# A change to a kernel

A Trainium2 kernel in raw Bass. Each change is traced through the code before it is run; then its result is given, and at the end why.

## The inputs

From the reference program:

~~~python
D_MODEL = 1024
BATCH = 1
SEQ = 256
DEPTH = 2
N_A = DEPTH // 2
N_B = DEPTH - N_A
GLA_HEADS = 4
GLA_QK = D_MODEL // 2
GLA_V = D_MODEL
GLA_HEAD_K = GLA_QK // GLA_HEADS
GLA_HEAD_V = GLA_V // GLA_HEADS
GATE_RANK = 16
GATE_TAU = 16.0
GLA_CHUNK = 64
GLA_IN = 2 * GLA_QK + 2 * GLA_V + GATE_RANK
SB_HEADS = 16
SB_HEAD_DIM = D_MODEL // SB_HEADS
BLOCK_Q = 128
D_FF = 4 * D_MODEL
DEEPNORM_ALPHA = (2.0 * DEPTH) ** 0.25
DEEPNORM_BETA = (8.0 * DEPTH) ** -0.25
LN_EPS = 1e-5
RMS_EPS = 1e-6
HEAD_DIM = 64
N_FOX_HEADS = D_MODEL // (2 * HEAD_DIM)
N_RET_HEADS = D_MODEL // (2 * HEAD_DIM)
FOX_WIDTH = N_FOX_HEADS * HEAD_DIM
RET_WIDTH = N_RET_HEADS * HEAD_DIM
MIX_WIDTH = FOX_WIDTH + RET_WIDTH
D_FF_2 = -(-8 * D_MODEL // (3 * 128)) * 128
CONV_WIDTH = 3
PLE_DIM = 256
Q_BLOCK = 128
RET_CHUNK = 128
ROPE_BASE = 10000.0
NORM_EPS = 1e-6
GN_EPS = 1e-5
IN_SIZES = (FOX_WIDTH, FOX_WIDTH, FOX_WIDTH, N_FOX_HEADS, RET_WIDTH, RET_WIDTH, RET_WIDTH, RET_WIDTH)
def setup_inputs(seed=0):
    out = dict(first_inputs(seed))
    for name, value in second_inputs(seed + 1).items():
        if name != "x":
            out[name + "_2"] = value
    return out
def setup_inputs(seed=0):
    import zlib
    import numpy as np
    out = dict(_drawn_inputs(seed))
    spreads = {}
    factors = {'gla_b_a': 4.48,
     'gla_norm_g': 8.0,
     'forget_bias_2': 25.52,
     'conv_b_2': 8.0,
     'ple_norm_w_2': 5.037}
    for name, (base, spread) in spreads.items():
        noise = np.random.default_rng([zlib.crc32(name.encode()), seed]).standard_normal(out[name].shape)
        drawn = base * np.exp(spread * noise) if base else spread * noise
        out[name] = __import__('jax').numpy.asarray(drawn.astype(out[name].dtype))
    for name, factor in factors.items():
        out[name] = (out[name] * factor).astype(out[name].dtype)
    return out
~~~

## The kernel

This version passes the check below. Parts that the changes do not touch are left out, as marked.

~~~python
import concourse.bass as bass
from concourse import mybir
from contextlib import ExitStack
import numpy as np
S = 256
D = 1024
NT = D // 128
FF = 4096
FF2 = 2816
DEPTH = 2
CW = 2048
N_UP = FF // 256
# ... lines 13 to 15 left out
LN_EPS, RMS_EPS = 1e-5, 1e-6
GN_EPS = LN_EPS
GLA_H, SB_H, FOX_H, RET_H = 4, 16, 8, 8
GLA_SCALE = 128 ** -0.5
C_GLA_IN = 0
C_GLA_O = C_GLA_IN + 12
C_MLP = [C_GLA_O + 4, 0]
C_SB_IN = C_MLP[0] + 2 * N_UP
C_SB_O = C_SB_IN + 12
C_MLP[1] = C_SB_O + 4
C_B2 = C_MLP[1] + 2 * N_UP
PER_B2 = 14 + 4 + 3 * N_FF + 1 + 4
C_IN = [C_B2 + PER_B2 * n for n in range(DEPTH)]
# ... lines 29 to 32 left out
C_END = [C_GATE[1] + j for j in (0, 1, 3, 4)]
N_CHUNKS = C_B2 + PER_B2 * DEPTH
RAW, SPLIT = 6, 3
AHEAD = 2
FREE = dict(gla_in=0, mlp0=12, sb_in=12 + N_UP, mlp1=24 + N_UP, in0=24 + 2 * N_UP, in1=38 + 2 * N_UP)
ZERO = dict(ffn0=0, ffn1=1)
H_OF = {1: 0, 7: 4, 11: 6}
# ... lines 40 to 44 left out
def build_program(nc, xT, xtok, lnp, wstream, wa1, wa2, wf, fbias, pT, params, consts, decay, fin, out):
# ... lines 46 to 48 left out
    with ctx:
        def sb(name, shape, dt=f32):
            return ctx.enter_context(nc.sbuf_tensor(name, shape, dt))
        def sem(name):
            return ctx.enter_context(nc.semaphore(name))
# ... lines 54 to 60 left out
        sq = sb("sq", [128, NT, S])
        qT = sb("qT", [128, NT, S])
        kT = sb("kT", [128, NT, S])
        v = sb("v", [128, 2, D])
        gT = sb("gT", [128, NT, S])
        hhi = sb("hhi", [128, 3, 2, S], f32r)
        hlo = sb("hlo", [128, 3, 2, S], f32r)
        misc = sb("misc", [128, 3072])
# ... lines 69 to 85 left out
        ident, blk, tri, neg = (const(n, 128) for n in ("ident", "blk", "tri", "neg"))
        ones = const("ones", 128)
# ... lines 88 to 96 left out
        yf, sqf, qf, kf, gf, hf = (flat(t) for t in (y, sq, qT, kT, gT, hT))
        wa2_sb = sqf[:, 1536:2048]
        rs = misc[:, 2048:3072]
# ... lines 100 to 104 left out
        def pair(t, j):
            return t[:, 2 * j:2 * j + 2, :]
        def two(ap):
            return ap.rearrange("p (t s) -> p t s", t=2)
        acc = ctx.enter_context(nc.psum_tensor("acc", [128, NT, S], f32))
        ring = ctx.enter_context(nc.psum_tensor("ring", [128, 4, 512], f32))
        def bank(i):
            return ring[:, i, :]
        def acc_bank(i):
            return acc[:, 2 * i:2 * i + 2, :].rearrange("p t s -> p (t s)")
# ... lines 115 to 118 left out
        chunk_used = sem("chunk_used")
        gemm_free = sem("gemm_free")
        v_half = sem("v_half")
# ... lines 122 to 129 left out
        xh_made, x_made, h_made = sem("xh_made"), sem("x_made"), sem("h_made")
        y_made, mean_done, yc_made = sem("y_made"), sem("mean_done"), sem("yc_made")
        sq_made, var_done, rs_made = (sem(n) for n in ("sq_made", "var_done", "rs_made"))
        up_half, half_cross, half_sum, half_sq, half_hid = (sem("last_" + n) for n in ("up", "cross", "sum", "sq", "hi"))
# ... lines 134 to 148 left out
        ln_acc, ln_mean, ln_rs, ln_h, ln_T = (sem("ln_" + n) for n in ("acc", "mean", "rs", "h", "T"))
        dve_own, act_own, pool_own = sem("dve_own"), sem("act_own"), sem("pool_own")
        (a1_done, a1_copied, gate_done, g_ln, g_cum, g_exp, g_kend, g_dec, g_attd, g_attc, g_attm, g_ktd, g_ktc,
         g_ud, g_st, g_od, g_sq, g_var, g_rs) = (sem("gla_" + n) for n in (
# ... lines 153 to 162 left out
        r_swap, r_rdy, r_s, r_m, r_o, r_vs, r_vc, r_sq, r_var, r_rs = (
            sem("ret_" + n) for n in ("swap", "rdy", "s", "m", "o", "vs", "vc", "sq", "var", "rs"))
        def tok(t, half):
# ... lines 166 to 170 left out
        def acc_crossed():
            return acc[:, 2:6, :].rearrange("p (b h) s -> p b h s", h=2)[:, :, 1, :]
        def acc_main():
            return acc[:, 2:6, :].rearrange("p (b h) s -> p b h s", h=2)[:, :, 0, :]
        def second_part(n):
            return acc_bank(0) if n == 3 else acc_bank(1)
        def four(ap):
            return ap.rearrange("p (f s) -> p f s", f=4)
        def x_part(x, t, half):
            return x[:, 4 * half:4 * half + 4, t * 128:t * 128 + 128]
        def piece(q):
# ... lines 182 to 187 stand in the diff
            return acc_bank(2 + h % 2) if h // 2 % 2 else bank(2 + h % 2)
        class Own:
            def __init__(self, eng, s):
                self.eng, self.s, self.n = eng, s, 0
            def mark(self, ins):
                self.n += 1
                ins.then_inc(self.s, 1)
                return self.n
            def need(self, n):
                self.eng.wait_ge(self.s, n)
            def sync(self, ins):
                self.need(self.mark(ins))
        block = ctx.enter_context(nc.Block())
        @block.sync
        def _(sp):
# ... lines 203 to 215 left out
            for made, n, t, e in ((out_made, 2, 0, 0), (out_made, 3, 0, 1), (out_scaled, 1, 1, 0), (out_made, 4, 1, 1)):
                sp.wait_ge(made, n)
                sp.dma_start(out[:, t, e * 512:e * 512 + 512], yf[:, tok(t, e)]).then_inc(out_in, 16)
# ... lines 219 to 223 left out
        def split_hi(act, c, m=0, per=RAW):
            if c >= N_CHUNKS:
                return
            act.wait_ge(raw_in[c % RAW], m * (16 * per // RAW) + 16 * (c // RAW + 1))
            if c >= SPLIT:
                act.wait_ge(chunk_used, m * per + (c - SPLIT + 1))
            act.copy(whi[:, c % SPLIT, :], raw[:, c % RAW, :]).then_inc(hi_made, 1)
        def split_lo(dve, c, m=0, per=RAW):
            if c >= N_CHUNKS:
                return
            dve.wait_ge(hi_made, m * per + (c + 1))
            if c >= SPLIT:
                dve.wait_ge(chunk_used, m * per + (c - SPLIT + 1))
            dve.tensor_tensor(wlo[:, c % SPLIT, :], raw[:, c % RAW, :], whi[:, c % SPLIT, :].bitcast(f32),
                              ALU.subtract).then_inc(lo_made, 1)
        @block.tensor
        def _(pe):
# ... lines 241 to 244 left out
            def gemm(c, b, x_need=None, m=0, between=None):
# ... lines 246 to 248 left out
                if x_need is not None:
                    for k in range(NT):
                        if k % 2 == 0:
                            pe.wait_ge(x_made, 4 * x_need + k // 2 + 1)
                        for t in range(2):
                            w = slice(k * 256 + t * 128, k * 256 + t * 128 + 128)
# ... lines 255 to 258 left out
                for t in range(2):
                    if t and between is not None:
                        between()
                    for k in range(NT):
# ... lines 263 to 269 stand in the diff
                for t in ts:
                    at = slice(t * 128, t * 128 + 128)
                    in_two = X is not None and t == 1 and second == 0
                    if X is not None:
# ... lines 274 to 279 stand in the diff
                        if in_two and i == 2:
                            pe.wait_ge(x_made, 4 * X + 3)
                        kk, w = 4 * second + i, slice(i * 512, i * 512 + 512)
                        mm = three(bank(b + t), xhi[:, kk, at], xlo[:, kk, at], wh[:, w], wl[:, w], kk == 0, kk == NT - 1,
                                   skip_group_check=True)
                    if second and t == 0:
                        mm.then_inc(v_half, 1)
                if 1 in ts:
                    mm.then_inc(chunk_used, 1)
# ... lines 289 to 310 left out
            def wide_gemm(c, b, x_need=None, mc=0, between=None, by_halves=False):
# ... lines 312 to 329 left out
                for k, t in [(k, t) for k in range(NT) for t in range(2)]:
                    if k % 2 == 0 and t == 0:
                        pe.wait_ge(x_made, 4 * x_need + k // 2 + 1)
# ... lines 333 to 338 left out
            def wide_half(c, X, t):
                at = slice(t * 128, t * 128 + 128)
                if t == 0:
                    pe.wait_ge(lo_made, c + 1)
                wh, wl = whi[:, c % SPLIT, :], wlo[:, c % SPLIT, :]
                for k in range(NT):
                    if t == 1 and k == 0:
                        pe.wait_ge(first_lo, {2: 1, 5: 3}[X])
                    elif k % 4 == (2 if t == 1 and k < 4 else 0):
                        pe.wait_ge(x_made, 4 * X + 2 * t + k // 4 + 1)
                    for f in range(2):
                        w, o = slice(k * 256 + f * 128, k * 256 + f * 128 + 128), two(bank(f))
                        pe.matmul(o[:, 0, at], wl[:, w], xhi[:, k, at], start=t == 0 and k == 0, stop=False,
                                  skip_group_check=True)
                        mm = pe.matmul(o[:, :, at], wh[:, w], xs[:, k, :, at], start=False, stop=k == NT - 1,
                                       skip_group_check=True)
                if t == 1:
                    mm.then_inc(chunk_used, 1)
            def query_half(t, ks):
                c, X, at = C_IN[0], 6, slice(t * 128, t * 128 + 128)
# ... lines 359 to 374 left out
            def rows_half(n, c, t, half, l1, l2, first, last, ks=range(2)):
                o, wh, wl = ln_bank(n, t, half), whi[:, c % SPLIT, :], wlo[:, c % SPLIT, :]
                for k in range(2):
                    w = slice(k * D + half * 512, k * D + half * 512 + 512)
                    at = slice(t * 128, t * 128 + 128)
# ... lines 380 to 386 left out
            def turn(n, t, src):
                for half in range(2):
                    in_two = t == 1 and half == 0
                    pe.wait_ge(*((first_h, n + 1) if in_two else (ln_h, 4 * n + 2 * t + half + 1)))
                    for f in range(4):
# ... lines 392 to 394 left out
                        at = t * D + half * 512 + f * 128
# ... lines 396 to 414 left out
            def rows_end(n, c0, X, early):
# ... lines 416 to 419 left out
                end = last_two(n, (c0 + 2, *x_of(2)), (c0 + 3, *x_of(3)), hf, early)
                next(end)
                pe.wait_ge(lo_made, c0 + 4)
# ... lines 423 to 429 stand in the diff
                    for t in range(2):
                        if j == 0 and t == 1:
                            before_second()
                        for half in range(2):
# ... lines 434 to 439 stand in the diff
                order = ([(k, t) for tq in range(0, NT, 4) for k in range(2) for t in range(tq, tq + 4)] if last else
                         [(k, t) for k in range(2) for t in range(NT)])
                for k, t in order:
                    w = slice(k * D + t * 128, k * D + t * 128 + 128)
                    mm = three(acc[:, t, :], whi[:, c % SPLIT, w], wlo[:, c % SPLIT, w], hhi[:, s, k, :],
# ... lines 445 to 448 left out
            def squares_sum(n, o):
                pe.wait_ge(sq_summed, n + 1)
                pe.matmul(o, ones, sq[:, 0, :], start=True, stop=True).then_inc(var_done, 1)
# ... lines 452 to 462 left out
            def product_by_rows(c0, X, before_high, after_first):
                for j in range(4):
# ... lines 465 to 467 left out
                    for half in range(2):
                        if j == 0 and half and before_high is not None:
                            pe.wait_ge(*before_high)
                        for k in range(2):
                            for t in range(4 * half, 4 * half + 4):
                                w = slice(k * D + t * 128, k * D + t * 128 + 128)
                                mm = three(bank(t // 2)[:, (t % 2) * 256:(t % 2) * 256 + 256], whi[:, c % SPLIT, w],
                                           wlo[:, c % SPLIT, w], xhi[:, 2 * j + k, :], xlo[:, 2 * j + k, :],
                                           j == 0 and k == 0 and t % 2 == 0, j == 3 and k == 1, skip_group_check=True)
                                if j == 3 and k == 1 and t % 2 and t < NT - 1:
                                    mm.then_inc(out_done, 1)
# ... lines 479 to 485 stand in the diff
                    if c + j == 0:
                        first_gemm()
                    elif c + j == 1:
                        second_gemm()
# ... lines 490 to 496 stand in the diff
                        between[j]()
                if wait_last:
                    pe.wait_ge(gemm_free, free + n)
            def mlp(n, x_need, last_src, early):
                c0, free, h0, m1 = C_MLP[n], FREE[f"mlp{n}"], N_UP * n, 2 * n + 1
                def hid(i):
                    return hhi[:, i % 3, :, :], hlo[:, i % 3, :, :]
                def step(i, m=0):
                    cu = c0 + 2 * i - 1
                    if i > 1:
                        pe.wait_ge(gemm_free, m * 6 + (free + i - 1))
# ... lines 508 to 550 left out
            def score_pair(b0, b1, t, l, r):
                even, odd = slice(0, 64), slice(64, 128)
# ... lines 553 to 572 left out
            def gate_input():
                pe.wait_ge(wa1_in, 16)
                by_fours(wa1_sb).then_inc(a1_done, 1)
            def gate_logits():
                pe.wait_ge(a1_copied, 1)
                pe.wait_ge(par_in, 3 * 16)
                for h in range(GLA_H):
                    mm = pe.matmul(acc[:, 2 + h, :], wa2_sb[:, h * 128:h * 128 + 128], a1_sb,
                                   start=(h % 2 == 0), stop=True, skip_group_check=True)
# ... lines 582 to 666 stand in the diff
                if p >= 2:
                    pe.wait_ge(s_w, 2 * p - 2)
                m0, m1 = score_pair(sb_bank(2 * p), sb_bank(2 * p + 1), p, kT, qT)
# ... lines 670 to 688 left out
            wide_product(C_SB_IN, 6, FREE["sb_in"], 3, range(4), {}, True, wait_last=False)
            for p in range(6):
                pe.wait_ge(gemm_free, FREE["sb_in"] + 5 + p)
# ... lines 692 to 730 left out
            for L in range(DEPTH):
                X = 6 + 4 * L
# ... lines 733 to 885 left out
        def _(act):
# ... lines 887 to 903 left out
            def power(r, psum, scale, eps):
                own.sync(act.activation(r, psum, ACT.Ln, bias=eps_col[eps], scale=scale))
                return act.activation(r, r, ACT.Exp, scale=-0.5)
# ... lines 907 to 909 left out
            def layer_norm(n, X, last=False):
# ... lines 911 to 942 left out
                def ahead_high(part):
# ... lines 944 to 948 left out
                    ins = act.copy(whi[:, c % SPLIT, cols], raw[:, c % RAW, cols])
# ... lines 950 to 971 left out
            def weighted_high(n, w, i0, j):
                act.wait_ge(y_made, 4 * n + j + 1)
                for t in (2 * j, 2 * j + 1):
                    ins = act.activation(xhi[:, t, :], hT[:, t, :], ACT.Copy, scale=par(w, i0 + t))
# ... lines 976 to 978 left out
            def evacuate(c, n, dest, between, first_row, rows_done):
                for j in range(n):
                    split_hi(act, c + j + AHEAD)
                    row = j - first_row
                    if row in (1, 3):
                        b = j % 4 - 1
                        act.wait_ge(v_half, rows_done + row // 2 + 1)
                        act.copy(v_rows(0, row // 2), bank(b)).then_inc(gemm_free, 1)
                        act.wait_ge(chunk_used, c + j + 1)
                        act.copy(v_rows(1, row // 2), bank(b + 1)).then_inc(gemm_free, 1)
                    elif row not in (0, 2):
                        act.wait_ge(chunk_used, c + j + 1)
                        d, func, scale = dest(j)
                        act.activation(d, two(bank(j % 4)), func, scale=scale).then_inc(gemm_free, 1)
                    if j in between:
                        between[j]()
            def v_rows(t, p):
                return v[:, t, p * 512:p * 512 + 512]
# ... lines 997 to 999 left out
            def mlp(n):
                c0, free, h0 = C_MLP[n], FREE[f"mlp{n}"], N_UP * n
# ... lines 1002 to 1040 left out
            def ffn(L):
# ... lines 1042 to 1050 left out
                def g_crossed(c, i, m=0):
                    act.wait_ge(chunk_used, m * RAW + (c + 1))
                    act.copy(two(yf[:, 512:1024]), cross_half(2)).then_inc(g_cross, 1)
                def high(i, m=0):
                    s = i % 2
                    act.wait_ge(prod_made, m * 2 + (b + i + 1))
                    act.copy(hhi[:, s, :, :], two(gf[:, s * 512:s * 512 + 512])).then_inc(prod_hi, 1)
# ... lines 1058 to 1077 left out
            def load_exp_ln():
                act.preload_act_table_set("natural_log_exp_and_others")
            load_exp_ln()
            act.dma_start(wa1_sb[:, :, :], wa1).then_inc(wa1_in, 16)
            for q in range(4):
                act.wait_ge(x_in[q], 16)
                act.copy(pair(xhi, q), pair(hT, q)).then_inc(xh_made, 1)
                act.wait_ge(piece_in[q], 16)
                act.copy(whi[:, 0, piece(q)], raw[:, 0, piece(q)]).then_inc(piece_hi if q < 3 else hi_made, 1)
            for i in range(2):
                act.wait_ge(raw_in[1] if i else half_in, 16)
                act.copy(whi[:, 1, half(i)], raw[:, 1, half(i)]).then_inc(hi_made if i else half_hi, 1)
# ... lines 1090 to 1092 left out
            def a1_copy():
                act.wait_ge(a1_done, 1)
                act.copy(a1_sb, acc[:, 0, :]).then_inc(a1_copied, 1)
# ... lines 1096 to 1098 left out
            def gate_ln():
                act.wait_ge(gate_done, 1)
                act.wait_ge(par_in, 3 * 16)
                for h in range(GLA_H):
                    n = own.mark(act.activation(sqf[:, h * 256:h * 256 + 256], acc[:, 2 + h, :], ACT.Abs,
                                                bias=par("b_a", h)))
                own.need(n)
                own.sync(act.activation(sqf[:, 0:1024], sqf[:, 0:1024], ACT.Exp, scale=-1.0))
                act.activation(sqf[:, 0:1024], sqf[:, 0:1024], ACT.Ln, bias=1.0).then_inc(g_ln, 1)
            def gate_exp():
                act.wait_ge(g_cum, 2)
                act.activation(yf[:, 0:1024], yf[:, 0:1024], ACT.Exp, scale=1 / 16).then_inc(g_exp, 1)
                act.activation(sqf[:, 0:1024], yf[:, 1024:2048], ACT.Exp, scale=1 / 16).then_inc(g_exp, 1)
# ... lines 1112 to 1123 stand in the diff
            def squares_of_o(h):
                act.wait_ge(g_od, h + 1)
# ... lines 1126 to 1147 stand in the diff
            high_of_o(3)
            load_gb(0)
            for j in range(1, 3):
                split_hi(act, C_GLA_O + j + AHEAD)
            layer_norm(0, 2)
            act.dma_start(misc[:, 0:2048], decay).then_inc(dec_in, 16)
# ... lines 1154 to 1172 left out
            def sb_out_high(j):
# ... lines 1174 to 1176 left out
                act.copy(pair(xhi, j), pair(acc, j % 2)).then_inc(xh_made, 1)
# ... lines 1178 to 1181 left out
            for p in range(6):
# ... lines 1183 to 1188 left out
                act.activation(d, two(bank(p % 2)), func, scale=scale).then_inc(gemm_free, 1)
# ... lines 1190 to 1208 left out
            for L in range(DEPTH):
                X = 6 + 4 * L
# ... lines 1211 to 1362 left out
        def _(dve):
# ... lines 1364 to 1367 left out
            def x_low(X, src, js=range(4)):
                for j in js:
                    dve.wait_ge(xh_made, 4 * X + j + 1)
                    dve.tensor_tensor(pair(xlo, j), src(j), pair(xhi, j).bitcast(f32), ALU.subtract).then_inc(x_made, 1)
# ... lines 1372 to 1464 left out
            def weighted_low(X, w, i0, js=range(4)):
                for j in js:
                    dve.wait_ge(xh_made, 4 * X + j + 1)
                    for t in (2 * j, 2 * j + 1):
                        ins = dve.scalar_tensor_tensor(xlo[:, t, :], hT[:, t, :], par(w, i0 + t),
# ... lines 1470 to 1476 left out
            def mlp(n):
                c0, free, h0 = C_MLP[n], FREE[f"mlp{n}"], N_UP * n
# ... lines 1479 to 1512 left out
                def last_low(t):
                    dve.wait_ge(*((hid_sq, h0 + i + 1) if t else (half_sq, n + 1)))
                    dve.wait_ge(*((hid_hi, h0 + i + 1) if t else (half_hid, n + 1)))
                    ins = dve.tensor_tensor(hlo[:, s, t, :], qT[:, 2 * s + t, :], hhi[:, s, t, :].bitcast(f32),
# ... lines 1517 to 1539 left out
            def ffn(L):
# ... lines 1541 to 1543 left out
                def a_part(c, i, m=0):
                    s = i % 2
                    at, half = yf[:, 1024:1536], yf[:, 0:512]
# ... lines 1547 to 1551 left out
                def conv(i, m=0):
                    s = i % 2
                    dve.wait_ge(a_copied, m * 2 + (b + i + 1))
                    for step in range(3):
                        for t in range(2):
                            o = kf[:, s * 512 + t * 256:s * 512 + t * 256 + 256]
                            at = s * 516 + t * 258 + 2 - step
                            tile = m * 4 + (2 * i + t)
                            w = pv[:, bass.ds(tile + (PV["conv_w"] + (3 * L + 2 - step) * FT), 1)]
                            if step == 0:
                                bias = pv[:, bass.ds(tile + (PV["conv_b"] + L * FT), 1)]
                                ins = dve.tensor_scalar(o, qf[:, at:at + 256], w, bias, ALU.mult, ALU.add)
                            else:
                                ins = dve.scalar_tensor_tensor(o, qf[:, at:at + 256], w, o, ALU.mult, ALU.add)
# ... lines 1566 to 1571 left out
                def gated(c, i, m=0, total=True):
                    s = i % 2
                    dve.wait_ge(gelu_made, m * 2 + (b + i + 1))
                    a = two(kf[:, 1024 + s * 512:1536 + s * 512])
                    dve.tensor_tensor(a, a, wide(rs1, 2), ALU.mult).then_inc(gelu_scaled, 1)
                    if i and total:
                        g_total(i, m)
                    dve.wait_ge(gelu_scaled, m * 2 + (b + i + 1))
                    dve.wait_ge(g_sum, m * 2 + (b + i + 1))
                    dve.tensor_tensor(gf[:, s * 512:s * 512 + 512], kf[:, 1024 + s * 512:1536 + s * 512],
                                      yf[:, 1536:2048], ALU.mult).then_inc(prod_made, 1)
# ... lines 1583 to 1624 left out
            dve.memset(yf[:, 0:256], 0.0).then_inc(zeros_made, 1)
            for q in range(4):
                x_low(0, lambda j: pair(hT, j), [q])
                dve.wait_ge(*((piece_hi, q + 1) if q < 3 else (hi_made, 1)))
                dve.tensor_tensor(wlo[:, 0, piece(q)], raw[:, 0, piece(q)], whi[:, 0, piece(q)].bitcast(f32),
                                  ALU.subtract).then_inc(piece_lo if q < 3 else lo_made, 1)
            for i in range(2):
# ... lines 1632 to 1638 stand in the diff
            dve.wait_ge(par_in, 3 * 16)
            dve.wait_ge(const_in, 16)
            for h in range(GLA_H):
                n = own.mark(dve.tensor_scalar(yf[:, h * 256:h * 256 + 256], acc[:, 2 + h, :], par("b_a", h), 0.0,
# ... lines 1643 to 1649 stand in the diff
            last.then_inc(g_cum, 1)
            dve.wait_ge(g_cum, 1)
# ... lines 1652 to 1696 stand in the diff
                    t = 2 * h + e
# ... lines 1698 to 1707 stand in the diff
            dve.wait_ge(x_made, 8)
            layer_norm(0, 2)
            split_lo(dve, C_GLA_O + 3 + AHEAD)
# ... lines 1711 to 1722 left out
            def sb_softplus(h):
                s, a = (h % 4) * 384, gf[:, (h % 5) * 384:(h % 5) * 384 + 384]
                dve.wait_ge(s_ln, h + 1)
                dve.scalar_tensor_tensor(yf[:, s:s + 384], sb_bank(h)[:, 0:384], 0.0, a, ALU.max, ALU.add).then_inc(s_sp, 1)
            def sb_low(h):
# ... lines 1728 to 1731 left out
                dve.tensor_tensor(sp_part(hlo, h), yf[:, s:s + 384], sp_part(hhi, h).bitcast(f32), ALU.subtract).then_inc(s_L, 1)
# ... lines 1733 to 1763 left out
            def add_to_h(j, psum):
                dve.tensor_tensor(pair(hT, j), pair(hT, j), psum, ALU.add).then_inc(y_made, 1)
            for L in range(DEPTH):
                X = 6 + 4 * L
# ... lines 1768 to 1790 left out
                own.sync(dve.tensor_tensor_scan(cum[:, 2, :], cst[0:FOX_H, CONST["ones"]:CONST["ones"] + S], cum[:, 1, :],
                                                0.0, ALU.mult, ALU.add))
# ... lines 1793 to 1796 left out
                for a in (0, 64):
                    ins = dve.scalar_tensor_tensor(cum_hl[a + 32:a + 32 + FOX_H, :], cum[:, 2, :], -1.0,
# ... lines 1799 to 1805 left out
                def centre_values():
# ... lines 1807 to 1810 left out
                    for t in range(2):
                        ins = dve.scalar_tensor_tensor(by_head[:, t], v_sum[:, t, :].unsqueeze(2).to_broadcast([128, RET_H, 64]),
# ... lines 1813 to 1896 left out
                for j in range(4):
# ... lines 1898 to 1902 left out
                    dve.tensor_tensor(pair(kT, j), two(bank(j)), wide(rs1, 2), ALU.mult).then_inc(z_scaled, 1)
# ... lines 1904 to 1915 left out
            def gated_rows(t, half):
                at, n = tok(t, half), 2 * half + t + 1
# ... lines 1918 to 1920 left out
                dve.tensor_tensor(qf[:, at], qf[:, at], kf[:, at], ALU.add).then_inc(y_made, 1)
# ... lines 1922 to 1927 left out
            dve.tensor_tensor(kf[:, tok(1, 0)], qf[:, tok(1, 0)], fin_gain[:, 0:512], ALU.mult).then_inc(out_made, 1)
            dve.wait_ge(end_sum, 2)
            dve.tensor_scalar(ln_st[:, :, 2:3], ln_st[:, :, 0:1], 1 / D, RMS_EPS, ALU.mult, ALU.add).then_inc(end_bias, 1)
# ... lines 1931 to 1933 left out
            for t, e in ((0, 0), (0, 1), (1, 1)):
                dve.wait_ge(end_rs, t + 1)
                dve.scalar_tensor_tensor(yf[:, tok(t, e)], qf[:, tok(t, e)], ln_st[:, t, 4:5],
                                         fin_gain[:, e * 512:e * 512 + 512], ALU.mult, ALU.mult).then_inc(out_made, 1)
        @block.gpsimd
        def _(pool):
            own = Own(pool, pool_own)
            for t in range(2):
                pool.wait_ge(g_attc, t + 1)
                a = sqf[:, 1024 + t * 512:1536 + t * 512]
                own.sync(pool.affine_select(out=a, in_=a, compare_op=ALU.is_ge, fill=0.0, base=0,
                                            pattern=[[0, 4], [1, 128]], channel_multiplier=-1))
                b = a.rearrange("p (h c) -> p h c", h=4)[:, :, 64:128]
                pool.affine_select(out=b, in_=b, compare_op=ALU.is_ge, fill=0.0, base=-64,
                                   pattern=[[0, 4], [0, 64]], channel_multiplier=1).then_inc(g_attm, 1)
            def strict(buf):
                d = buf.rearrange("p (b s) -> p b s", b=3)[:, 0:3:2, :]
                return pool.affine_select(out=d, in_=d, compare_op=ALU.is_gt, fill=0.0, base=0,
                                          pattern=[[0, 2], [1, 128]], channel_multiplier=-1)
            pool.wait_ge(const_in, 16)
            pool.tensor_copy(signs[:, :], cst[:, CONST["tri"]:CONST["tri"] + 256]).then_inc(signs_made, 1)
            for p in range(SB_H // 2 + 1):
                if p < SB_H // 2:
                    for h in (2 * p, 2 * p + 1):
                        pool.wait_ge(s_sp, h + 1)
                        own.sync(strict(yf[:, (h % 4) * 384:(h % 4) * 384 + 384]))
                        if h >= 4:
                            pool.wait_ge(s_lw, h - 3)
                        pool.tensor_copy(sp_part(hhi, h), yf[:, (h % 4) * 384:(h % 4) * 384 + 384]).then_inc(s_hi, 1)
                if p:
                    for g in (2 * p - 2, 2 * p - 1):
                        pool.wait_ge(s_w, g + 1)
                        strict(sqf[:, (g % 4) * 384:(g % 4) * 384 + 384]).then_inc(s_wm, 1)
            for L in range(DEPTH):
# ... lines 1968 to 1970 left out
                for a in (0, 32, 64, 96):
                    r = slice(a, a + FOX_H)
                    ins = pool.tensor_copy(pick[r, :, :], ident[r, r].unsqueeze(2).to_broadcast([FOX_H, FOX_H, 128]))
                    if a == 96:
                        ins.then_inc(pick_made, 1)
def _tiles(a, n=None):
    return np.ascontiguousarray(a.reshape(-1, 128, a.shape[-1]).transpose(1, 0, 2))
def _cols(w):
    n = w.shape[1] // 256
    return w.reshape(NT, 128, n, 256).transpose(2, 1, 0, 3).reshape(n, 128, CW)
def _wide_cols(w):
    n = w.shape[1] // 512
    return w.reshape(2, 4, 128, n, 512).transpose(3, 0, 2, 1, 4).reshape(2 * n, 128, CW)
def _rows(w):
    n = w.shape[0] // 256
# ... lines 1986 to 1992 stand in the diff
        for s in range(1, N_UP):
            parts.extend([up[s:s + 1], down[s - 1:s]])
        parts.append(down[N_UP - 1:])
    mlp(0)
    kw, vw = i["kv_w"][:, 0:D], i["kv_w"][:, D:]
    by_turns = np.stack([_cols(kw), _cols(i["sb_w_q"][0])], axis=1).reshape(8, 128, CW)
    parts.extend([_wide_cols(vw), by_turns, _rows(i["sb_w_o"][0])])
# ... lines 2000 to 2003 left out
        parts.extend((_wide_cols if p is fv or p is rv else _cols)(p) for p in (fq, fk, fv, rq, rk, rv, rg))
# ... lines 2005 to 2017 left out
    return np.concatenate(parts, axis=0)
# ... lines 2019 to 2029 left out
def _constants():
# ... lines 2031 to 2036 left out
    parts = dict(ident=p == f, ones=np.ones((128, 256)), blk=p // 64 == f // 64, tri=-(p >= f).astype(float),
# ... lines 2038 to 2073 left out
~~~

## The check

Each version is built for the chip and then run in the instruction-level simulator with its race detector on. The run must end, and the outputs must be finite and agree with the reference within bounds. A version can fail by a data race, a semaphore race, a deadlock, NaN or inf, wrong values, a read of memory that it has not written, or a refusal by the build. The simulator fills memory that was never written with NaN and refuses most reads of bytes that still belong to an earlier tile. The race detector takes semaphore waits and drains, with what follows from them, as order. Queue order serves between TensorE's matmuls and transposes, except in the row-tile case below; on another engine it does not order a compute instruction's write after an earlier compute instruction's read, whatever the distance. It also counts as data races, when nothing orders them, two engines on one PSUM bank and 32-partition quadrant, reads included; two matmuls from different row tiles of one tiling mode into one bank and quadrant; and two Pool instructions in which different Q7 cores both read or both write the same 16 partitions, the cores being counted from each operand's start partition. A wait on an engine's compute instruction covers its earlier compute instructions. Most reads of SBUF or PSUM bytes last written under another tensor's name are refused, padding included.

## Change 1, to the kernel above

~~~diff
--- before.py
+++ after.py
@@ -182,6 +182,8 @@
             return slice(q * 512, q * 512 + 512)
         def half(i):
             return slice(i * 1024, i * 1024 + 1024)
+        def var_of_o(h):
+            return bank(h)[:, 0:256] if h < 2 else acc_bank(h - 2)[:, 0:256]
         def gains(n):
             return kf if n == 2 else sqf
         def sb_bank(h):
@@ -263,7 +265,7 @@
                         w = slice(k * 256 + t * 128, k * 256 + t * 128 + 128)
                         mm = three(outs[t], wh[:, w], wl[:, w], xhi[:, k, :], xlo[:, k, :], k == 0, k == NT - 1)
                 mm.then_inc(chunk_used, 1)
-            def rows_wide(c, b, second, ts=(0, 1), X=None, before_second_bank=None):
+            def rows_wide(c, b, second, ts=(0, 1), X=None, before_second_bank=None, halfway=None):
                 wh, wl = whi[:, c % SPLIT, :], wlo[:, c % SPLIT, :]
                 by_parts = c == C_SB_IN + 1
                 pe.wait_ge(*((second_lo, 1) if by_parts else (lo_made, c + 1)))
@@ -274,6 +276,8 @@
                         pe.wait_ge(*((first_lo, 2) if in_two else (x_made, 4 * X + 2 * t + second + 1)))
                     if t and before_second_bank is not None:
                         pe.wait_ge(gemm_free, before_second_bank)
+                    if t and halfway is not None:
+                        halfway()
                     for i in range(4):
                         if by_parts and t == 0 and i == 2:
                             pe.wait_ge(lo_made, c + 1)
@@ -423,7 +427,7 @@
                 pe.wait_ge(x_made, 4 * X + 4)
                 for _ in end:
                     pass
-            def rows_product(n, c0, X, before_second, early):
+            def rows_product(n, c0, X, before_second, after_first, early):
                 for j in range(2):
                     pe.wait_ge(lo_made, c0 + j + 1)
                     pe.wait_ge(x_made, 4 * X + j + 1)
@@ -434,6 +438,8 @@
                             mm = rows_half(n, c0 + j, t, half, xhi[:, 2 * j:2 * j + 2, :], xlo[:, 2 * j:2 * j + 2, :],
                                            j == 0, False)
                     mm.then_inc(chunk_used, 1)
+                    if j == 0:
+                        after_first()
                 rows_end(n, c0, X, early)
             def down(c, s, mc=0, last=False):
                 pe.wait_ge(lo_made, mc + (c + 1))
@@ -479,7 +485,7 @@
                     mm.then_inc(chunk_used, 1)
                     if j == 0 and after_first is not None:
                         after_first()
-            def wide_product(c, n, free, x_need, tokens, between, second_half=False, wait_last=True):
+            def wide_product(c, n, free, x_need, tokens, between, second_half=False, wait_last=True, halfway={}):
                 for j in range(n):
                     if j >= 4:
                         pe.wait_ge(gemm_free, free + j - 3)
@@ -490,7 +496,7 @@
                     elif j in tokens:
                         rows_wide(c + j, j % 4 - j % 2, j % 2, (1,) if second_half and j == 0 else (0, 1),
                                   x_need if second_half and j < 2 else None,
-                                  free + j - 2 if j >= 4 and j % 2 == 0 else None)
+                                  free + j - 2 if j >= 4 and j % 2 == 0 else None, halfway.get(j))
                     else:
                         gemm(c + j, j % 4, x_need if j == 0 else None)
                     if j in between:
@@ -582,85 +588,66 @@
                 mm.then_inc(gate_done, 1)
             def columns(b):
                 return acc_bank(b)
-            def turned_keys():
+            def keys_and_scores():
+                pe.wait_ge(g_kend, 1)
                 for h in range(GLA_H):
-                    pe.wait_ge(g_kend, h + 1)
-                    for t in range(2):
-                        mm = pe.transpose(columns(t)[:, h * 128:h * 128 + 128], kT[:, 4 + h, t * 128:t * 128 + 128], ident)
+                    mm = pe.transpose(columns(0)[:, h * 128:h * 128 + 128], kT[:, 4 + h, 0:128], ident)
                 mm.then_inc(g_ktd, 1)
                 pe.wait_ge(g_dec, 1)
                 for t in range(2):
                     tok = slice(t * 128, t * 128 + 128)
                     for h in range(GLA_H):
-                        mm = pe.matmul(columns(2 + t)[:, h * 128:h * 128 + 128], kT[:, h, tok], qT[:, h, tok],
-                                       start=True, stop=True)
+                        pe.matmul(columns(2 + t)[:, h * 128:h * 128 + 128], kT[:, h, tok], qT[:, h, tok], start=True,
+                                  stop=True, skip_group_check=True)
+                for t, even in ((0, slice(192, 256)), (1, slice(128, 192))):
+                    for h in range(GLA_H):
+                        mm = pe.matmul(columns(2 + t)[0:64, h * 128 + 64:h * 128 + 128], kT[:, 4 + h, even],
+                                       qT[:, h, t * 128 + 64:t * 128 + 128], start=True, stop=True, skip_group_check=True)
                     mm.then_inc(g_attd, 1)
-            keT = two(yf[:, 0:1024])
+            keT = yf[:, 0:512]
             attm = two(sqf[:, 1024:2048])
-            def update(n, h):
-                r = slice(64 * (n % 2), 64 * (n % 2) + 64)
-                return pe.matmul(columns(2 * (n % 2) + h // 2)[:, (h % 2) * 256:(h % 2) * 256 + 256],
-                                 keT[r, n // 2, h * 128:h * 128 + 128], v[r, n // 2, h * 256:h * 256 + 256],
-                                 start=True, stop=True)
-            def first_updates():
-                pe.wait_ge(gemm_free, FREE["gla_in"] + 8)
-                pe.wait_ge(g_ktc, 1)
-                pe.wait_ge(g_attc, 2)
-                for h in range(GLA_H):
-                    for n in range(2):
-                        mm = update(n, h)
-                        if h == GLA_H - 1:
-                            mm.then_inc(g_ud, 1)
-            def last_update():
-                pe.wait_ge(g_st, 1)
-                for h in range(GLA_H):
-                    mm = update(2, h)
+            def updates(p):
+                pe.wait_ge(gemm_free, FREE["gla_in"] + 9 + 2 * p)
+                if p == 0:
+                    pe.wait_ge(g_ktc, 1)
+                    pe.wait_ge(g_attc, 2)
+                else:
+                    pe.wait_ge(g_st, 1)
+                for h in (2 * p, 2 * p + 1):
+                    mm = pe.matmul(columns(2)[:, (h % 2) * 256:(h % 2) * 256 + 256], keT[:, h * 128:h * 128 + 128],
+                                   v[:, 0, h * 256:h * 256 + 256], start=True, stop=True, skip_group_check=True)
                 mm.then_inc(g_ud, 1)
-            def output(h):
-                for e in range(2):
-                    ec = h * 256 + e * 128
-                    for t in range(2):
-                        pe.matmul(acc[:, 2 * h + e, t * 128:t * 128 + 128], v[:, t, ec:ec + 128],
-                                  attm[:, t, h * 128:h * 128 + 128], start=True, stop=False, skip_group_check=True)
-                        for n in (2 * t, 2 * t + 1):
-                            if n:
-                                sc = (n - 1) * 1024 + ec
-                                mm = pe.matmul(acc[:, 2 * h + e, n * 64:n * 64 + 64], misc[:, sc:sc + 128],
-                                               qT[:, h, n * 64:n * 64 + 64], start=False, stop=True,
-                                               skip_group_check=True)
-                mm.then_inc(g_od, 1)
-            def variance(h):
-                if h < 2:
+            def outputs(p):
+                pe.wait_ge(g_attm, 2)
+                pe.wait_ge(g_st, p + 1)
+                pe.wait_ge(gemm_free, FREE["gla_in"] + 10 + 2 * p)
+                for h in (2 * p, 2 * p + 1):
+                    for e in range(2):
+                        ec = h * 256 + e * 128
+                        for t in range(2):
+                            mm = pe.matmul(acc[:, 2 * h + e, t * 128:t * 128 + 128], v[:, t, ec:ec + 128],
+                                           attm[:, t, h * 128:h * 128 + 128], start=True, stop=t == 0,
+                                           skip_group_check=True)
+                        mm = pe.matmul(acc[:, 2 * h + e, 128:256], misc[:, ec:ec + 128], qT[:, 4 + h, 0:128], start=False,
+                                       stop=True, skip_group_check=True)
+                    mm.then_inc(g_od, 1)
+            def variances_of(p):
+                if p:
+                    pe.wait_ge(h_made, H_OF[1] + 2)
+                for h in (2 * p, 2 * p + 1):
                     pe.wait_ge(sq_added, h + 1)
-                    pe.matmul(bank(2 + h)[:, 0:256], ones, kT[:, 2 * h, :], start=True, stop=True).then_inc(g_var, 1)
-                    return
-                pe.wait_ge(g_sq, h + 1)
-                pe.wait_ge(g_rs, h - 1)
-                for e in range(2):
-                    mm = pe.matmul(bank(2 + h % 2)[:, 0:256], ones, kT[:, 2 * h + e, :],
-                                   start=(e == 0), stop=(e == 1))
-                mm.then_inc(g_var, 1)
-            def first_outputs():
-                pe.wait_ge(g_attm, 2)
-                pe.wait_ge(g_st, 3)
-                output(0)
-                output(1)
-            wide_product(C_GLA_IN, 12, FREE["gla_in"], 0, range(4, 8),
-                         {0: gate_input, 2: gate_logits, 7: turned_keys, 8: first_updates, 9: last_update,
-                          10: first_outputs}, wait_last=False)
-            pe.wait_ge(gemm_free, FREE["gla_in"] + 11)
-            variance(0)
-            pe.wait_ge(gemm_free, FREE["gla_in"] + 12)
-            variance(1)
-            output(2)
-            output(3)
-            variance(2)
-            variance(3)
+                    pe.matmul(var_of_o(h), ones, kT[:, 2 * h, :], start=True, stop=True,
+                              skip_group_check=True).then_inc(g_var, 1)
+            wide_product(C_GLA_IN, 12, FREE["gla_in"], 0, range(8, 12),
+                         {0: gate_input, 2: gate_logits, 8: keys_and_scores, 9: lambda: updates(0),
+                          10: lambda: variances_of(0)}, wait_last=False, halfway={10: lambda: outputs(0)})
+            updates(1)
+            pe.wait_ge(g_rs, 2)
             def sb_first_rows():
                 rows_wide(C_SB_IN, 0, 0, (0,), 3)
                 pe.wait_ge(x_made, 4 * 3 + 2)
                 busy(bank(1)[:, 0:256], 2)
-            rows_product(0, C_GLA_O, 1, lambda: pe.wait_ge(g_rs, GLA_H), lambda: wide_half(C_MLP[0], 2, 0))
+            rows_product(0, C_GLA_O, 1, lambda: outputs(1), lambda: variances_of(1), lambda: wide_half(C_MLP[0], 2, 0))
             mlp(0, 2, hf, sb_first_rows)
             def sb_scores(p):
                 pe.wait_ge(gemm_free, FREE["sb_in"] + 6 + 2 * (p // 2))
@@ -1112,12 +1099,14 @@
                 act.activation(sqf[:, 1024:2048], yf[:, 1024:2048], ACT.Exp, scale=-1 / 16).then_inc(g_exp, 1)
             def gla_dest(j):
                 if j < 4:
-                    return pair(qT if j < 2 else kT, j % 2), ACT.Copy, 1.0
-                return pair(gT, j - 8), ACT.Silu, 1.0
+                    return pair(gT, j), ACT.Silu, 1.0
+                return pair(kT if j < 6 else qT, j % 2), ACT.Copy, 1.0
+            def gates():
+                load_exp_ln()
+                gate_ln()
             def keys_copied():
                 act.wait_ge(g_ktd, 1)
-                own.mark(act.copy(yf[:, 0:512], acc_bank(0)))
-                act.copy(yf[:, 512:1024], acc_bank(1)).then_inc(g_ktc, 1)
+                act.copy(yf[:, 0:512], acc_bank(0)).then_inc(g_ktc, 1)
                 for t in range(2):
                     act.wait_ge(g_attd, t + 1)
                     act.copy(sqf[:, 1024 + t * 512:1536 + t * 512], acc_bank(2 + t)).then_inc(g_attc, 1)
@@ -1126,22 +1115,26 @@
                 act.activation(pair(kT, h), pair(acc, h), ACT.Square).then_inc(g_sq, 1)
             def inverse_root_of_o(h):
                 act.wait_ge(g_var, h + 1)
-                power(rs[:, h * 256:h * 256 + 256], bank(2 + h % 2)[:, 0:256], 1 / 256, RMS_EPS).then_inc(g_rs, 1)
+                power(rs[:, h * 256:h * 256 + 256], var_of_o(h), 1 / 256, RMS_EPS).then_inc(g_rs, 1)
             def high_of_o(h):
                 act.wait_ge(h_made, H_OF[1] + h + 1)
                 act.copy(pair(xhi, h), pair(y, h)).then_inc(xh_made, 1)
             def first_squares():
                 squares_of_o(0)
                 squares_of_o(1)
-            evacuate(C_GLA_IN, 12, gla_dest, {0: a1_copy, 2: gate_ln, 5: gate_exp, 7: keys_copied, 10: first_squares}, 4, 0)
-            load_exp_ln()
+            evacuate(C_GLA_IN, 11, gla_dest, {0: a1_copy, 3: gates, 5: gate_exp, 8: keys_copied, 10: first_squares}, 8, 0)
             inverse_root_of_o(0)
             inverse_root_of_o(1)
+            act.wait_ge(v_half, 2)
+            act.copy(v_rows(0, 1), bank(2)).then_inc(gemm_free, 1)
             high_of_o(0)
+            split_hi(act, C_GLA_IN + 11 + AHEAD)
+            act.wait_ge(chunk_used, C_GLA_IN + 12)
+            act.copy(v_rows(1, 1), bank(3)).then_inc(gemm_free, 1)
+            high_of_o(1)
+            split_hi(act, C_GLA_O + AHEAD)
             squares_of_o(2)
             squares_of_o(3)
-            high_of_o(1)
-            split_hi(act, C_GLA_O + AHEAD)
             inverse_root_of_o(2)
             inverse_root_of_o(3)
             high_of_o(2)
@@ -1632,7 +1625,7 @@
                 dve.wait_ge(*((hi_made, 2) if i else (half_hi, 1)))
                 dve.tensor_tensor(wlo[:, 1, half(i)], raw[:, 1, half(i)], whi[:, 1, half(i)].bitcast(f32),
                                   ALU.subtract).then_inc(lo_made if i else half_lo, 1)
-            for c in range(2, AHEAD + 3):
+            for c in range(2, AHEAD + 4):
                 split_lo(dve, c)
             b4 = yf[:, 1024:2048]
             dve.wait_ge(g_ln, 1)
@@ -1643,7 +1636,7 @@
                                                ALU.add, ALU.min))
             own.need(n)
             own.sync(dve.tensor_tensor(yf[:, 0:1024], yf[:, 0:1024], sqf[:, 0:1024], ALU.subtract))
-            split_lo(dve, 3 + AHEAD)
+            split_lo(dve, 4 + AHEAD)
             for h in range(GLA_H):
                 s = slice(h * 256, h * 256 + 256)
                 last = dve.tensor_tensor_scan(b4[:, s], scanm, yf[:, s], 0.0, ALU.mult, ALU.add)
@@ -1652,45 +1645,40 @@
             b3 = b4.rearrange("p (a c) -> p a c", c=64)
             dve.tensor_tensor(yf[:, 0:1024].rearrange("p (a c) -> p a c", c=64), b3[:, :, 63:64].to_broadcast([128, 16, 64]),
                               b3, ALU.subtract).then_inc(g_cum, 1)
-            for c in (4, 5):
-                split_lo(dve, c + AHEAD)
-            dve.wait_ge(gemm_free, 4)
+            split_lo(dve, 5 + AHEAD)
+            def last_of(n):
+                return sq[:, 0:4, n * 64 + 63:n * 64 + 64].to_broadcast([128, 4, 64])
+            dve.wait_ge(gemm_free, 6)
             dve.wait_ge(g_exp, 1)
-            for h in range(GLA_H):
-                dve.tensor_tensor(kT[:, 4 + h, :], kT[:, h, :], y[:, h, :], ALU.mult).then_inc(g_kend, 1)
+            own.mark(dve.tensor_tensor(kT[:, 4:8, 192:256], kT[:, 0:4, 0:64], y[:, 0:4, 0:64], ALU.mult))
+            n = own.n
+            dve.tensor_tensor(kT[:, 4:8, 64:192], kT[:, 0:4, 64:192], y[:, 0:4, 64:192], ALU.mult)
+            dve.wait_ge(g_exp, 2)
+            own.need(n)
+            dve.tensor_tensor(kT[:, 4:8, 0:64], kT[:, 4:8, 192:256], last_of(1), ALU.mult).then_inc(g_kend, 1)
+            dve.wait_ge(g_exp, 3)
+            dve.wait_ge(g_kend, 1)
+            dve.tensor_tensor(kf[:, 0:1024], kf[:, 0:1024], sqf[:, 1024:2048], ALU.mult)
             split_lo(dve, 6 + AHEAD)
-            dve.wait_ge(g_exp, 3)
-            dve.wait_ge(g_kend, GLA_H)
-            own.mark(dve.scalar_tensor_tensor(qf[:, 0:1024], qf[:, 0:1024], GLA_SCALE, sqf[:, 0:1024], ALU.mult, ALU.mult))
-            dve.tensor_tensor(kf[:, 0:1024], kf[:, 0:1024], sqf[:, 1024:2048], ALU.mult).then_inc(g_dec, 1)
+            split_lo(dve, 7 + AHEAD)
+            dve.wait_ge(gemm_free, 8)
+            own.sync(dve.scalar_tensor_tensor(qf[:, 0:1024], qf[:, 0:1024], GLA_SCALE, sqf[:, 0:1024], ALU.mult, ALU.mult))
+            dve.tensor_copy(qT[:, 4:8, 0:64], qT[:, 0:4, 128:192])
+            dve.tensor_tensor(qT[:, 4:8, 64:128], qT[:, 0:4, 192:256], last_of(2), ALU.mult).then_inc(g_dec, 1)
             dve.wait_ge(wf_in, 16)
             for L in range(DEPTH):
                 w = pv[:, PV["attn_w"] + 8 * L:PV["attn_w"] + 8 * L + 8].unsqueeze(2).to_broadcast([128, NT, 32])
                 ins = dve.tensor_tensor(wf_sb[:, L, :, :], wf_sb[:, L, :, :], w, ALU.mult)
             ins.then_inc(wf_made, 1)
-            split_lo(dve, 7 + AHEAD)
             split_lo(dve, 8 + AHEAD)
-            for n in range(3):
-                dve.wait_ge(g_ud, max(n + 1, 2))
-                for h in range(GLA_H):
-                    u = acc_bank(2 * (n % 2) + h // 2)[:, (h % 2) * 256:(h % 2) * 256 + 256]
-                    at = n * 1024 + h * 256
-                    if n == 0:
-                        ins = dve.tensor_copy(misc[:, at:at + 256], u)
-                    else:
-                        d = sqf[:, h * 256 + n * 64 + 63:h * 256 + n * 64 + 64]
-                        ins = dve.scalar_tensor_tensor(misc[:, at:at + 256], misc[:, at - 1024:at - 768], d, u,
-                                                       ALU.mult, ALU.add)
-                ins.then_inc(g_st, 1)
-                dve.wait_ge(g_st, n + 1)
-                if n == 1:
-                    split_lo(dve, 9 + AHEAD)
-            split_lo(dve, 10 + AHEAD)
-            for h in range(2):
+            split_lo(dve, 9 + AHEAD)
+            def state(p):
+                dve.wait_ge(g_ud, p + 1)
+                dve.tensor_copy(misc[:, p * 512:p * 512 + 512], acc_bank(2)).then_inc(g_st, 1)
+            def added_squares(h):
                 dve.wait_ge(g_sq, h + 1)
                 dve.tensor_tensor(kT[:, 2 * h, :], kT[:, 2 * h, :], kT[:, 2 * h + 1, :], ALU.add).then_inc(sq_added, 1)
-            split_lo(dve, 11 + AHEAD)
-            for h in range(GLA_H):
+            def gated(h):
                 dve.wait_ge(g_rs, h + 1)
                 own.sync(dve.tensor_tensor(pair(y, h), pair(acc, h), wide(rs[:, h * 256:h * 256 + 256], 2), ALU.mult))
                 for e in range(2):
@@ -1698,10 +1686,22 @@
                     ins = dve.scalar_tensor_tensor(y[:, t, :], y[:, t, :], par("gla_g", e), gT[:, t, :],
                                                    ALU.mult, ALU.mult)
                 ins.then_inc(h_made, 1)
-                if h:
-                    x_low(1, lambda i: pair(y, i), [h - 1])
-                if h == 1:
-                    split_lo(dve, C_GLA_O + AHEAD)
+            state(0)
+            split_lo(dve, 10 + AHEAD)
+            added_squares(0)
+            added_squares(1)
+            gated(0)
+            x_low(1, lambda i: pair(y, i), [0])
+            gated(1)
+            x_low(1, lambda i: pair(y, i), [1])
+            state(1)
+            split_lo(dve, 11 + AHEAD)
+            split_lo(dve, C_GLA_O + AHEAD)
+            added_squares(2)
+            added_squares(3)
+            gated(2)
+            gated(3)
+            x_low(1, lambda i: pair(y, i), [2])
             x_low(1, lambda i: pair(y, i), [GLA_H - 1])
             for j in range(1, 3):
                 split_lo(dve, C_GLA_O + j + AHEAD)
@@ -1986,7 +1986,8 @@
     return w.reshape(n, 2, 128, D).transpose(0, 2, 1, 3).reshape(n, 128, CW)
 def _stream(i):
     w = i["gla_w_in"][0]
-    parts = [_cols(w[:, 0:1024]), _wide_cols(w[:, 1024:2048]), _cols(w[:, 2048:3072]), _rows(i["gla_w_o"][0])]
+    parts = [_cols(w[:, 2048:3072]), _cols(w[:, 512:1024]), _cols(w[:, 0:512]), _wide_cols(w[:, 1024:2048]),
+             _rows(i["gla_w_o"][0])]
     def mlp(n):
         up, down = _cols(i["mlp_w_up"][n]), _rows(i["mlp_w_down"][n])
         parts.append(up[0:1])
~~~

### Trace

1. Hunks in order.
 - `var_of_o(h)`: variance goes to bank 0, bank 1, acc bank 0, acc bank 1.
 - `rows_wide`, `wide_product`: a `halfway` callback before the second token tile.
 - `rows_product`: an `after_first` callback after j = 0.
 - PE GLA part: `keys_and_scores`, `updates(p)`, `outputs(p)`, `variances_of(p)` replace the old routines; `keT` shrinks to `yf[:, 0:512]`; tokens become 8..11.
 - ACT: gate columns first with Silu, `gates`, a shorter `keys_copied`, `evacuate` with 11 trips and a hand-written tail.
 - DVE: `split_lo` positions move; decayed keys are built in `kT[:, 4:8]` and shifted queries in `qT[:, 4:8]`; `state`, `added_squares`, `gated` are reordered.
 - `_stream`: chunks become gate 0-3, k 4-5, q 6-7, v 8-11.
 - The gpsimd block has no hunk.

2. Do stream and destinations agree? j = 0..3 goes to `pair(gT, j)` with Silu, j = 4, 5 to `kT` pairs 0, 1, j = 6, 7 to `qT` pairs 0, 1. This matches columns 2048:3072, 512:1024, 0:512. Yes.

3. Is `gemm_free` counted right? j = 0..7 gives 8. j = 9 is row 1, b = 0, and copies banks 0 and 1, giving 10. The tail copies banks 2 and 3, giving 12. PE at j = 8 waits 5 and, for its second bank, 6; at j = 10 it waits 7 and 8. Banks 2 and 3 were freed by 7 and 8. `updates(0)` waits 9, which is `v[:, 0, 0:512]`; `outputs(0)` waits 10. The counts agree.

4. Can the splits deadlock? DVE splits low parts 2..5 before `g_ln`. ACT has made high 5 at the start of j = 3, before `gates`. Low 6 needs high 6 (j = 4), low 7 needs high 7 (start of j = 5, before `gate_exp` waits `g_cum` 2). Low 8 and 9 need high parts from j = 6, 7, and `gemm_free` 8 follows. Low 10 needs high 10 from j = 8 before `keys_copied`. Low 11 needs high 11 at j = 9, after `keys_copied`, whose inputs depend only on `g_kend` and `g_dec`, already signalled. Low 12 needs high 12 at j = 10 and `chunk_used` 10. No cycle appears on these lines.

5. Does `g_kend` cover all three key writes? It sits on the third one; a wait on an engine's compute instruction covers its earlier compute instructions. The third reads `192:256` written by the first, and `own.need(n)` stands between. The next k product waits `g_kend` 1. The write-after-read is closed by `dve.wait_ge(g_kend, 1)`.

6. PSUM in the score phase: gate logits lie in acc banks 1 and 2. PE writes bank 2 after `g_dec`, which follows DVE's reads and, through `g_ln`, ACT's. The 64-partition score matmuls overwrite a sub-block of the same bank with `start=True`; the Trainium skill's PSUM page states that clearing touches bits, not data, and nothing accumulates there. Both use all 128 rows, so no second row tile is involved.

7. What do the scores mean? For t = 0 the second loop puts chunk 0 keys (`192:256`) against queries 64:128 into partitions 0:64, columns `h*128 + 64 : h*128 + 128`. These are the even-to-odd terms inside a 128-token tile. `outputs` adds `misc` state only for tokens 128:256, from tile 0, so the cross terms must survive in `attm`.

8. Do they survive? Pool still runs, on `b = a...[:, :, 64:128]`, `fill=0.0, base=-64, pattern=[[0, 4], [0, 64]], channel_multiplier=1` with `is_ge`. The value is p - 64, so partitions 0..63 are filled with zero. That is exactly the block just computed. Chunk 0 to 1 and chunk 2 to 3 contributions are lost: finite wrong values, on every schedule.

9. Who else uses `keT`? It is `yf[:, 0:512]`, and `yf` is `flat(y)`. `updates(0)` reads heads 0, 1 (`yf[:, 0:256]`); `updates(1)` reads heads 2, 3 (`yf[:, 256:512]`). `gated(0)` writes `pair(y, 0)`, rows 0 and 1 of y, which is `yf[:, 0:512]`. Is this write ordered after `updates(1)`?
 - `gated(0)` waits `g_rs` 1, set by ACT after `g_var` 1, set by `variances_of(0)` in `between[10]`.
 - PE's queue puts `updates(1)` after that, past the whole j = 11 product.
 - DVE waits `g_ud` 2 only in `state(1)`, which stands after `gated(0)` and `gated(1)`.

10. Could the opposite order be enforced? `updates(1)` waits `gemm_free` 11 and `g_st` 1. Number 11 is ACT's copy of bank 2, issued before `high_of_o(0)`, so no `h_made` is implied. `g_st` 1 is `state(0)`, before `gated(0)` on DVE. Neither direction is ordered. DVE's write and PE's read of `yf[:, 256:512]` are therefore an unordered pair, whatever the timing; if DVE lands first, heads 2, 3 also get a wrong state.

11. The removed code had all updates before `first_outputs` behind `g_st` 3, so its `gated` came after the last read of `keT`. Splitting the updates into two removed that order.

12. Remaining places. `updates(1)` writes acc bank 2 after `g_st` 1, when DVE has read it. `outputs(1)` waits `g_st` 2 before overwriting bank 2. `variances_of(1)` writes acc banks 0, 1 only after `h_made` + 2, so after both `gated` reads. `squares_of_o(2)` writes `kT` rows 4, 5 after `g_od` 3, past every PE read of them. States lie in `misc[:, 0:1024]`, `rs` at 2048 up, apart.

13. Two faults stand: the unordered `gated(0)` write against `updates(1)`, present on every schedule because no semaphore path joins them, and the unchanged Pool mask that zeroes needed scores. The race would be reported during the run, ahead of the output comparison. The forecast is a data race, with wrong values behind it.

Verdict before the run: it fails with a data race (chance of passing: 3 in 100).

### Result

The version failed with a data race.

~~~text
RaceCondition: Single-core race (core 0)
READ(y) without proper synchronization with prior op WRITE(y) which is DVE instruction #47, but this READ is only synchronized with DVE instructions through #44.
Prior Instruction I-7827 : DVE TensorScalarPtr out=[dt.float32@y_set+256:[[2048, 128], [1, 256]]] in=[dt.float32@y_set+256:[[2048, 128], [1, 256]], dt.float32@pv_set+69:[[302, 128], [1, 1]], dt.float32@gT_set+256:[[2048, 128], [1, 256]]] op0=AluOpType.mult reverse0=False op1=AluOpType.mult reverse1=False apply_transpose=False is_tensor_scalar_addr=False is_scalar_tensor_tensor=True is_tensor_tensor_scan=False negate_second_output=False  update:S[h_made]++1
Current Instruction I-728 :  PE Matmult wait:S[gla_st]>=1 out=[dt.float32@acc_set+1024:[[2048, 128], [1, 256]]] in=[dt.float32@v_set+512:[[2048, 128], [1, 256]], dt.float32@y_set+256:[[2048, 128], [1, 128]]] start_tensor_calc=True stop_tensor_calc=True tile_size=(128, 128) tile_position=(0, 0) 
~~~

## Trying a fix

Steps 9 and 10 found it: DVE #47 writes `y` at 256, in `gated(0)`; PE's head 2 read in `updates(1)` is ordered only through #44. `keT` needs bytes whose next write follows `g_ud` 2. Step 8's Pool mask must also keep the cross scores.

~~~diff
--- before.py
+++ after.py
@@ -605,5 +605,5 @@
                                        qT[:, h, t * 128 + 64:t * 128 + 128], start=True, stop=True, skip_group_check=True)
                     mm.then_inc(g_attd, 1)
-            keT = yf[:, 0:512]
+            keT = yf[:, 1024:1536]
             attm = two(sqf[:, 1024:2048])
             def updates(p):
@@ -1107,5 +1107,6 @@
             def keys_copied():
                 act.wait_ge(g_ktd, 1)
-                act.copy(yf[:, 0:512], acc_bank(0)).then_inc(g_ktc, 1)
+                act.wait_ge(g_exp, 3)
+                act.copy(yf[:, 1024:1536], acc_bank(0)).then_inc(g_ktc, 1)
                 for t in range(2):
                     act.wait_ge(g_attd, t + 1)
@@ -1942,9 +1943,6 @@
                 pool.wait_ge(g_attc, t + 1)
                 a = sqf[:, 1024 + t * 512:1536 + t * 512]
-                own.sync(pool.affine_select(out=a, in_=a, compare_op=ALU.is_ge, fill=0.0, base=0,
-                                            pattern=[[0, 4], [1, 128]], channel_multiplier=-1))
-                b = a.rearrange("p (h c) -> p h c", h=4)[:, :, 64:128]
-                pool.affine_select(out=b, in_=b, compare_op=ALU.is_ge, fill=0.0, base=-64,
-                                   pattern=[[0, 4], [0, 64]], channel_multiplier=1).then_inc(g_attm, 1)
+                pool.affine_select(out=a, in_=a, compare_op=ALU.is_ge, fill=0.0, base=0,
+                                   pattern=[[0, 4], [1, 128]], channel_multiplier=-1).then_inc(g_attm, 1)
             def strict(buf):
                 d = buf.rearrange("p (b s) -> p b s", b=3)[:, 0:3:2, :]
~~~

`yf[:, 1024:1536]` is next written by `gated(2)`, after `state(1)` waits `g_ud` 2. ACT's wait for `g_exp` 3 closes its own reads of the cumulated gates there, and `g_cum` 2 closes DVE's. The remaining Pool select is causal over all 128 tokens, so the cross block survives, and `g_attm` still reaches 2. The traced counts and decays agree; the risk lies in left-out lines that use these buffers. Chance of passing: 86 in 100.

The patched version passed the check.

The run confirms that the three hunks together pass; it was not made on a chip. The patch cures both faults: `keT` now lies where DVE writes next in `gated(2)`, behind `g_ud` 2, and the cross scores reach `attm`. `act.wait_ge(g_exp, 3)` only orders ACT's copy after its own earlier read. The updates stay in two halves, with `gated(0)` and `gated(1)` between the two states on DVE. No run tested a hunk alone, so the need for the mask hunk rests on the code and the check's rule, not on a run.

## Why change 1 failed

The rule is the check's: waits or drains, or what follows from them, must order a read with the other engine's write, and two names for one memory, `yf` and `y`, make no difference. Before the change `g_st` 3 put all updates ahead of `gated`. A chip is exposed too: the Trainium skill's overview says engines run in parallel and unsynchronized access to one memory is a real hazard.

For the mask the rule is plain arithmetic: a fill after the scores are written must keep each causal score that no state term replaces. Before the change the state carried the term from chunk to chunk, so the fill was right.

The trace in hindsight. The forecast was right. Steps 9 and 10 decided it, and the message shows the same bytes and the same wait, with DVE's write first. Step 11's account of the removed order also holds.

The recounts agree: `gemm_free` 9 to 12, the split of low 12 at `chunk_used` 10, and p - 64 filling partitions 0 to 63. Step 8 has no run of its own; the patched version agrees with it but does not measure it, since no run kept the mask with the race gone. Step 10's statement that nothing orders the two is borne out by the message.

To carry over. When a change splits a phase in two and moves a consumer between the halves, check every buffer that the second half still reads, through views such as `yf` and `y`, against the writes of the moved consumer.
